# A change to a kernel

A Trainium2 kernel in raw Bass. Each change is traced through the code before it is run; then its result is given, and at the end why.

## The inputs

From the reference program:

~~~python
D_MODEL = 2048
BATCH = 1
SEQ = 256
DEPTH = 2
D_FOURIER = D_MODEL // 2
FOURIER_GROUPS = 8
FOURIER_GROUP_DIM = D_FOURIER // FOURIER_GROUPS
V_HEAD_DIM = 128
D_ATTN = D_MODEL // 2
N_HEADS = D_ATTN // V_HEAD_DIM
QK_NOPE_DIM = 128
QK_ROPE_DIM = 64
QK_HEAD_DIM = QK_NOPE_DIM + QK_ROPE_DIM
Q_LORA_RANK = D_MODEL // 4
KV_LORA_RANK = D_MODEL // 8
D_MIX = D_FOURIER + D_ATTN
IN_SPLITS = (D_FOURIER, D_FOURIER, Q_LORA_RANK, KV_LORA_RANK, QK_ROPE_DIM, D_ATTN)
D_IN = sum(IN_SPLITS)
ROPE_THETA = 10000.0
Q_BLOCK = 128
NORM_EPS = 1e-6
DEEPNORM_ALPHA = (2 * DEPTH) ** 0.25
DEEPNORM_BETA = (8 * DEPTH) ** -0.25
EPS = 1e-6
POOL_WINDOWS = (2, 4, 8, 16)
POOL_GROUPS = len(POOL_WINDOWS)
POOL_WIDTH = D_MODEL // 2
POOL_GC = POOL_WIDTH // POOL_GROUPS
DSA_HEADS = 16
DSA_HEAD_DIM = 64
DSA_WIDTH = DSA_HEADS * DSA_HEAD_DIM
IDX_HEADS = 16
IDX_DIM = 64
DSA_MAX_TOPK = 256
SWA_Q_HEADS = 32
SWA_KV_HEADS = 4
SWA_HEAD_DIM = 64
SWA_WIDTH = SWA_Q_HEADS * SWA_HEAD_DIM
def setup_inputs(seed=0):
    out = dict(first_inputs(seed))
    for name, value in second_inputs(seed + 1).items():
        if name != "x":
            out[name + "_2"] = value
    return out
def setup_inputs(seed=0):
    import zlib
    import numpy as np
    out = dict(_drawn_inputs(seed))
    spreads = {}
    factors = {'b_ada': 4.751,
     'q_norm': 8.0,
     'w_q_b': 3.031,
     'kv_norm': 8.0,
     'even_norm_2': 3.85,
     'even_pool_scale_2': 8.0,
     'even_q_gain_2': 8.0,
     'even_k_gain_2': 8.0,
     'odd_norm_2': 8.0,
     'odd_q_gain_2': 8.0,
     'odd_k_gain_2': 8.0,
     'odd_sinks_2': 34.63}
    for name, (base, spread) in spreads.items():
        noise = np.random.default_rng([zlib.crc32(name.encode()), seed]).standard_normal(out[name].shape)
        drawn = base * np.exp(spread * noise) if base else spread * noise
        out[name] = jnp.asarray(drawn.astype(out[name].dtype))
    for name, factor in factors.items():
        out[name] = (out[name] * factor).astype(out[name].dtype)
    return out
~~~

## The kernel

This version passes the check below. Parts that the changes do not touch are left out, as marked.

~~~python
import math
from collections import Counter
from contextlib import ExitStack
import numpy as np
import concourse.bass as bass
from concourse import mybir
F32 = mybir.dt.float32
F32R = mybir.dt.float32r
I32 = mybir.dt.int32
ALU = mybir.AluOpType
ACT = mybir.ActivationFunctionType
AX = mybir.AxisListType
D = 2048
S = 256
KT = D // 128
# ... lines 16 to 21 left out
NSTG = 9
EXTRA = 9
NSPLIT = 4
# ... lines 25 to 27 left out
QT, QR, KN, VV, KR, UU, PP, PT, LAT, FM = 0, 2048, 3072, 5120, 7168, 7424, 9472, 10496, 11520, 13056
RAW, SQ = 3072, 4608
# ... lines 30 to 33 left out
PLACE = dict(qn=16, kvn=24, ps=28, en=36, on=52, even_q_gain_2=68, even_k_gain_2=69, odd_q_gain_2=70, odd_k_gain_2=71)
# ... lines 35 to 37 left out
        self.free = [(b, ()) for b in bufs]
    def get(self):
        return self.free.pop(0)
    def put(self, b, *signals):
        self.free.append((b, signals))
class Plan:
# ... lines 44 to 47 left out
        self.jobs = []
        self.banks = Free([0, 1])
        self.pairs = Free([0, 1, 2])
        self.tmps = Free([0, 1])
        self.his = Free(range(NSPLIT))
# ... lines 53 to 73 left out
        self.ar = ()
        self.mm_last = self.ln_in = self.later = self.pool_mm = self.toep = None
        self.ss = None
    def tick(self, name, by=1):
        self.count[name] += by
        return (name, self.count[name])
    def step(self, kind, **s):
        self.order.append((kind, s))
        return s
# ... lines 83 to 118 left out
    def prep(self, job):
        slot, free = self.stgs.get()
        while not self.starting and slot >= NSTG:
            self.retired.extend(free)
            slot, free = self.stgs.get()
        job["slot"] = slot
        ld = self.tick(f"landed{slot}", 16 * len(job["src"]))
        job["ld"] = ld
        self.step("load", slot=slot, src=job["src"], free=free)
        if job["mode"] == "split":
            hi, hfree = self.his.get()
            job["hi"] = hi
            a, b = self.tick("hi"), self.tick("lo")
            self.step("split", slot=slot, n=job["n"], hi=hi, ld=ld, hfree=hfree, hi_done=a)
            job["split"] = b
        elif job["mode"] == "ada":
            job["dve"](job)
    def run(self):
        n = len(self.jobs)
        held, weights = [], 0
        for i in range(n + AHEAD):
            job = self.jobs[i] if i < n else dict(mode=None)
            fill = job["mode"] in ("split", "raw", None)
            if weights == AHEAD and fill:
                j = next(x for x in held if x["mode"] in ("split", "raw"))
                if j.get("first"):
                    j["first"]()
            if i < n:
                if job.get("last_chunk"):
                    self.starting = False
                self.prep(job)
                held.append(job)
            weights += fill
            if 2 <= i < n + 2 and self.jobs[i - 2]["mode"] == "pe":
                self.jobs[i - 2]["mm"](self.jobs[i - 2])
            while weights > AHEAD or self.starting and len(held) > AHEAD:
                j = held.pop(0)
                if j.get("pre"):
                    j["pre"]()
                if j.get("mm") and j["mode"] != "pe":
# ... lines 159 to 161 left out
                if j["mode"] in ("split", "raw"):
# ... lines 163 to 165 left out
    def group(self, cols, units, post, pre=None, late=None):
        g = {}
        n = sum(c[2] for c in cols)
        for q in range(8):
            src, at = [], 0
            for (w, c0, m) in cols:
                src.append((at, m, w, 2 * q, c0))
                at += m
            def body(job, q=q):
                if q == 0:
                    g["pair"], g["free"] = self.pairs.get()
                tok = self.tick("mm")
                self.step("mm", q=q, pair=g["pair"], free=g["free"] if q == 0 else (), split=job["split"],
                          hi=job["hi"], slot=job["slot"], units=units, h=[self.h[2 * q], self.h[2 * q + 1]],
                          h_hi=[self.h_hi[2 * q], self.h_hi[2 * q + 1]] if job.get("fresh") else None)
                self.his.put(job["hi"], tok)
                self.stgs.put(job["slot"], tok)
                g["mm"] = tok
                self.mm_last = tok
# ... lines 185 to 189 left out
                    self.pair_put(g["pair"], *free)
            self.jobs.append(dict(mode="split", src=src, n=n, mm=body, pre=pre if q == 0 else late if q == 3 else None,
                                  post=done if q == 7 else None))
    def direct(self, nk, src, units, base, post, Tk, pre=None):
        g = {}
        nq = nk // 2
        for q in range(nq):
            def body(job, q=q):
                free = ()
# ... lines 199 to 212 stand in the diff
        per = 1024 // n
        for q in range(KT // per):
            def body(job, q=q):
                free = ()
                if q == 0:
                    st["a"], free = self.accs.get()
                    st["t"] = [None, None]
                prev = list(st["t"])
                for i in range(per):
                    st["t"][i] = self.tick("ada")
                self.step("ada", slot=job["slot"], per=per, n=n, q=q, a=st["a"], free=free, prev=prev, ld=job["ld"])
                self.stgs.put(job["slot"], st["t"][per - 1])
            def fin():
                f = c0 // 128
                acc = st["t"][per - 1]
                mm = None
                if c0 < 2 * D:
# ... lines 230 to 232 left out
                    self.step("ada_col", bank=b, free=fr, n=n, per=per, a=st["a"], acc=acc, mm=mm, f=f, o=48 * l + f,
                              add=c0 >= D, mod_free=self.mod_free)
                    for g in range(n // 512):
                        self.mod[l, c0 // 512 + g] = u
                    self.banks.put(b, u)
                else:
                    for g in range(n // 512):
                        b, fr = self.now(self.banks)
                        mm, u = self.tick("ada_mm"), self.tick("gate_row")
                        gg = c0 // 512 + g - 8
# ... lines 243 to 247 left out
            src = (0, n, f"w_ada{l}", per * q, c0)
            out.append(dict(mode="ada", src=[src], n=n, dve=body, post=fin if q == KT // per - 1 else None))
        return out
    def ada_pe(self, g):
        st, out = {}, []
        for q in range(KT // 2):
            for half in range(2):
                def body(job, q=q, half=half):
                    if half == 0:
                        st["shift"] = job
# ... lines 258 to 262 left out
                    self.step("adap", q=q, bank=st["bank"], free=st["free"] if q == 0 else (),
                              slots=[other["slot"], job["slot"]], ld=[other["ld"], job["ld"]])
                    self.stgs.put(other["slot"], mm)
                    self.stgs.put(job["slot"], mm)
                    st["mm"] = mm
                    if q == KT // 2 - 1:
# ... lines 269 to 272 left out
                src = (0, 512, "w_ada0", 2 * q, half * D + g * 512)
                out.append(dict(mode="pe", src=[src], n=512, mm=body))
# ... lines 275 to 282 left out
    def transposed(self, how, l, qs):
        for q in qs:
# ... lines 285 to 288 left out
            a, hh, c = self.tick("tr_even" if q % 2 == 0 else "tr_odd"), self.tick("h_hi"), self.tick("h_lo")
            self.h_hi[2 * q] = self.h_hi[2 * q + 1] = hh
            need = [t for k in (2 * q, 2 * q + 1) for t in (self.mod[l, 4 + k // 4], self.mod[l, k // 4])] if how == "mod" else []
            self.step("trans", q=q, how=how, bank=b, free=fr, src=toks, mm=mm, tmp=i, tfree=ifree, need=need, aff=a,
                      hh=hh, h_free=self.h_free)
# ... lines 294 to 311 left out
    def post_norm(self, l):
        tk = [self.tick("post_norm") for _ in range(4)]
        s = dict(l=l, ln=self.ln_in, x=self.x[1, 3], mv=self.small(4), v=self.small(2), y=self.small(2), t=self.small(2),
                 z_free=self.z_free, out=tk)
# ... lines 316 to 322 left out
        self.ar = (tk[3],)
# ... lines 324 to 344 left out
    def y_split(self, qs, last):
        c = None
        for q in qs:
            hh, c = self.tick("h_hi"), self.tick("h_lo")
# ... lines 349 to 353 left out
        self.pbuf.free = [f for f in self.pbuf.free if f[0] != 3]
        self.later()
        c = self.y_split((6, 7), None)
        self.z_free = c
# ... lines 358 to 396 left out
    def mla(self, l):
        w = f"w_in{l}"
        Tk, arf = {}, []
# ... lines 400 to 403 left out
        def raw_post(first, n):
            def post(pair, mm):
                free = []
                if l == 0 and first == 0:
                    arf.extend(self.retired)
                    arf.extend(t for slot, toks in self.stgs.free for t in toks if slot >= NSTG)
                for b in range(n):
                    c, a = self.tick("raw"), self.tick("raw_sq")
                    self.step("raw_out", pair=pair, b=b, o=(first + b) * S, mm=mm, free=tuple(arf), raw=c)
                    Tk["sq", first + b], Tk["raw", first + b] = a, c
                    free += [c]
                if first == 4:
                    a = self.tick("kr_out")
                    self.step("kr_out", pair=pair, mm=mm, free=tuple(arf))
                    free.append(a)
# ... lines 419 to 435 left out
        def latents():
# ... lines 437 to 444 left out
            ry = self.tick("lat_y")
            yield
            i, ifree = yield from self.take(self.tmps)
            d = self.tick("lat_diag")
            self.step("lat_diag", tmp=i, tfree=ifree, y=y, ry=ry)
            yield
            yield
            yield
            m2 = self.tick("lat_bc")
# ... lines 454 to 463 stand in the diff
        def u_post(j):
            def post(pair, mm):
                a = self.tick("u_out")
                self.step("u_out", pair=pair, mm=mm, j=j, free=tuple(arf))
                Tk["u", j] = a
                for g in range(4 * j, 4 * j + 4):
                    self.start(fourier(g))
                return [a]
            return post
# ... lines 473 to 503 left out
        def need_lat():
            self.drain(lambda: "lat" in Tk and "kr" in Tk)
# ... lines 506 to 515 left out
        def q_src(q, g):
            at, out = 0, []
            for o, n in ((0, 128), (192, 128), (128, 64), (320, 64)):
                out.append((at, n, f"w_q_b{l}", 2 * q, g * 384 + o))
                at += n
            return out
        for g in range(4):
            self.direct(4, lambda q, g=g: q_src(q, g), UQ, 0, q_post(g), Tk, pre=need_lat)
        def kv_post(g):
            def post(pair, mm):
                a, c = self.tick("k_out"), self.tick("v_out")
                self.step("kv_out", pair=pair, mm=mm, g=g, free=tuple(arf), lat=Tk["lat"])
# ... lines 528 to 534 left out
        for g in range(4):
            self.direct(2, lambda q, g=g: [(0, 512, f"w_kv_b{l}", 2 * q, g * 512)], UKV, 4, kv_post(g), Tk)
# ... lines 537 to 587 left out
    def softmax_heads(self, kind, h, Tk, qtok, ktok, ttok, rq, mask, zb):
# ... lines 589 to 591 left out
        mm = self.tick("sm_mm")
        self.step("sm_mm", layer=kind, h=h, banks=[b0, b1], free=[f0, f1], q=qtok, k=ktok)
        yield
        L, nm, nmx, ss, es, ex, d = ([None, None] for _ in range(7))
# ... lines 596 to 627 left out
        mm = self.tick("sv_mm")
# ... lines 629 to 638 left out
        mm = None
# ... lines 640 to 662 left out
    def k_norm(self, parts, sq, raw, gq, gk, Tk, second=False):
# ... lines 664 to 692 left out
    def even(self):
        w = "even_w_in"
        Tk, arf = {}, []
# ... lines 696 to 727 left out
        def scores():
            last = None
            while ("k", 0) not in Tk or "iw" not in Tk:
                yield
            for h in range(0, 16, 2):
# ... lines 733 to 736 left out
                L, a = [None, None], [None, None]
# ... lines 738 to 743 left out
                for n in range(2):
# ... lines 745 to 747 left out
                    last = c
# ... lines 749 to 806 left out
        Tk, arf, tm = {}, [], {}
# ... lines 808 to 843 left out
    def interleave(self, n0, extra, n1, some):
        body = self.jobs[n0:]
# ... lines 846 to 875 left out
    def whole(self):
# ... lines 877 to 879 left out
        first, rest = self.jobs[0:24], self.jobs[24:]
# ... lines 881 to 916 left out
        self.jobs[6]["pre"] = setup_bias
        self.jobs[14]["pre"] = setup
        n0 = len(self.jobs)
        self.jobs.extend(rest)
        self.w_out(0, "w_out0")
        ex = []
        for c0 in (2 * D, 2 * D + 1024):
            ex += self.ada(0, c0, 1024)
        for c0 in (0, 1024, D, D + 1024):
            ex += self.ada(1, c0, 1024)
# ... lines 927 to 933 left out
        for c0 in (2 * D, 2 * D + 1024):
            ex += self.ada(1, c0, 1024)
# ... lines 936 to 950 left out
def unit(kind, bk, off, c0, n=128, t=0):
    return dict(kind=kind, bk=bk, off=off, c0=c0, n=n, t=t)
# ... lines 953 to 960 left out
    def wait_ge(self, signal):
        if signal is None:
            return
        name, v = signal
        if self.passed.get(name, 0) < v:
            self.passed[name] = v
            self.eng.wait_ge(SEM[name], v)
# ... lines 968 to 970 left out
SEM = {}
def build(nc, A):
    with ExitStack() as ctx:
        def sb(name, shape, dt=F32):
            return ctx.enter_context(nc.sbuf_tensor(name, shape, dt))
# ... lines 976 to 980 left out
        SEM.clear()
        for n in names:
            SEM[n] = ctx.enter_context(nc.semaphore(n))
        with ExitStack() as same:
            stg = [same.enter_context(nc.sbuf_tensor(f"stg{i}", [128, 2, 512], F32)) for i in range(NSTG)]
            AR = same.enter_context(nc.sbuf_tensor("AR", [128, 14080], F32))
        wlo = [sb(f"wlo{i}", [128, 2, 512], F32R) for i in range(NSTG)]
        ARL = sb("ARL", [128, 14080], F32R)
        whi = [sb(f"whi{i}", [128, 2, 512], F32R) for i in range(NSPLIT)]
# ... lines 990 to 996 stand in the diff
        for whole, tiles in ((AR, stg), (ARL, wlo)):
            tiles += [whole[:, 3072 + i * 1024:4096 + i * 1024].rearrange("p (k n) -> p k n", k=2) for i in range(EXTRA)]
        RX = sb("RX", [128, 768])
        CZ = RX[:, 0:512].rearrange("p (k n) -> p k n", k=16)
        IDN = sb("IDN", [128, 128])
        ONE = sb("ONE", [128, 128])
        ROT = sb("ROT", [128, 128])
        SWP = sb("SWP", [128, 128])
        HLF = sb("HLF", [128, 192])
        TRI = sb("TRI", [128, 128])
        COS = sb("COS", [128, S])
        SIN = sb("SIN", [128, S])
        CSS = sb("CSS", [128, 2, 256])
        CF = sb("CF", [128, 2, 128])
        ROWS = sb("ROWS", [80, 128])
        VEC = sb("VEC", [128, 80])
        BRW = sb("BRW", [96, 128])
        BCL = sb("BCL", [128, 96])
        CA = sb("CA", [128, 16])
        MOD = sb("MOD", [128, 32])
        IB = sb("IB", [128, 3])
        INVF, BLK = IB[:, 0:1], IB[:, 1:3]
        STA = sb("STA", [128, 2, 4, 6])
        SM = sb("SM", [128, 512])
        RIW = sb("RIW", [128, 144])
        SNK = sb("SNK", [128, 32])
        SS2 = sb("SS2", [128, 8])
        PM = [ctx.enter_context(nc.psum_tensor(f"PM{i}", [128, 512], F32)) for i in range(4)]
        PB = [ctx.enter_context(nc.psum_tensor(f"PB{i}", [128, 512], F32)) for i in range(4)]
        PM += PB[2:4]
        scr = nc.dram_tensor("r_scratch", [64, 384], F32, kind="Internal").ap()
        cst = A["consts"]
        XN = Z[:, :, :].rearrange("p k s -> p (k s)").rearrange("p (t n) -> p t n", t=2)
# ... lines 1030 to 1035 left out
        def ar(o, n):
            return AR[:, o:o + n]
        def sm(o, n):
            return SM[:, o:o + n]
        def bcast(ap, n):
            return bass.AP(ap.tensor, ap.offset, [list(ap.ap[0]), [0, n]])
# ... lines 1042 to 1045 left out
        def staged(s, i):
            t = stg[s["slot"]]
            return t[:, i, :] if s["per"] == 2 else t[:, :, :].rearrange("p k n -> p (k n)")
        def pbuf(i):
            return RX[:, 0:512] if i == 2 else ar(LAT if i == 3 else PP + 512 * i, 512)
# ... lines 1051 to 1069 left out
        def sync(e):
# ... lines 1071 to 1075 left out
            for kind, s in plan.order:
                if kind == "load":
                    slot = s["slot"]
                    q.wait_all(s["free"])
                    for (at, n, w, k, c0) in s["src"]:
                        if n <= 512:
                            dst = stg[slot][:, :, at:at + n]
                            src = weights[w][k * 128:(k + 2) * 128, c0:c0 + n].rearrange("(k p) n -> p k n", p=128)
                        else:
                            dst = stg[slot][:, :, :].rearrange("p k n -> p (k n)")
                            src = weights[w][k * 128:(k + 1) * 128, c0:c0 + n]
                        e.dma_start(dst, src).then_inc(SEM[f"landed{slot}"], 16)
            q.wait_ge(("out_landed", 128))
            q.wait_ge(("scr_landed", 32))
        def gpsimd(e):
            q = Queue(e)
            e.dma_start(BRW[:, :], A["b_ada"].rearrange("l (b p) -> (l b) p", p=128)).then_inc(SEM["brw_landed"], 16)
            for dst, src in (
# ... lines 1094 to 1097 left out
                e.dma_start(dst, src).then_inc(SEM["const_landed"], 16)
            for place, n, src in (("qn", 8, A["q_norm"]), ("kvn", 4, A["kv_norm"]), ("ps", 8, A["even_pool_scale_2"]),
                                  ("en", 16, A["even_norm_2"]), ("on", 16, A["odd_norm_2"])):
                at = PLACE[place]
                e.dma_start(ROWS[at:at + n, :], src.rearrange("l (b p) -> (l b) p", p=128)).then_inc(SEM["rows_landed"], 16)
            for name in ("even_q_gain_2", "even_k_gain_2", "odd_q_gain_2", "odd_k_gain_2"):
                at = PLACE[name]
                for h in range(2):
                    src = cst[0:1, 4608:4672] if name.startswith("even") and h == 0 else A[name]
                    e.dma_start(ROWS[at:at + 1, 64 * h:64 * h + 64], src).then_inc(SEM["rows_landed"], 16)
            e.dma_start(AR[0:1, 512:768].bitcast(I32), A["positions"]).then_inc(SEM["pos_landed"], 16)
            e.dma_start(AR[0:32, 384:416], A["rel_bias_2"]).then_inc(SEM["rel_landed"], 16)
            e.dma_start(SNK[:, :], bass.AP(A["odd_sinks_2"].tensor, 0, [[0, 128], [1, 32]])).then_inc(SEM["rel_landed"], 16)
            def toeplitz(dst, h0, n):
                src = bass.AP(scr.tensor, h0 * 384, [[1, 128], [384, n], [1, 256]])
                e.dma_start(dst.rearrange("p (h j) -> p h j", h=n), src).then_inc(SEM["toep_landed"], 16)
            for kind, s in plan.order:
# ... lines 1115 to 1123 left out
                elif kind == "ln_load":
                    q.wait_ge(s["scores"])
                    for o, v in ((0, A["ln_g"]), (D, A["ln_b"])):
                        src = bass.AP(v.tensor, s["l"] * D, [[0, 128], [1, D]])
                        e.dma_start(ar(o, D), src).then_inc(SEM["ln_landed"], 16)
# ... lines 1129 to 1147 left out
        def tensor(e):
# ... lines 1149 to 1151 left out
            def mm(out, l, r, start, stop):
                return e.matmul(out, l, r, start=start, stop=stop, skip_group_check=True)
            for kind, s in plan.order:
                if "bank" in s and kind != "setup":
                    B = PB[s["bank"]]
                if kind == "mm":
                    q.wait_all(s["free"])
                    q.wait_ge(s["split"])
                    H, L = whi[s["hi"]], wlo[s["slot"]]
                    ins = None
                    for kk in range(2) if s["h_hi"] else ():
                        k = 2 * s["q"] + kk
                        q.wait_ge(s["h_hi"][kk])
                        opened = set()
                        for u in s["units"]:
                            b = PM[2 * s["pair"] + u["bk"]]
                            first = k == 0 and u["bk"] not in opened
                            opened.add(u["bk"])
                            for W in (H, L):
                                w = W[:, kk, u["c0"]:u["c0"] + u["n"]]
                                if u["kind"] == "A":
                                    mm(b[0:u["n"], u["off"]:u["off"] + S], w, Hh[:, k, :], first and W is H, False)
                                else:
                                    tk = slice(u["t"] * 128, u["t"] * 128 + 128)
                                    mm(b[:, u["off"]:u["off"] + u["n"]], Hh[:, k, tk], w, first and W is H, False)
                    for kk in range(2) if s["h_hi"] else ():
                        k = 2 * s["q"] + kk
                        q.wait_ge(s["h"][kk])
                        for u in s["units"]:
                            b = PM[2 * s["pair"] + u["bk"]]
                            w = H[:, kk, u["c0"]:u["c0"] + u["n"]]
                            if u["kind"] == "A":
                                ins = mm(b[0:u["n"], u["off"]:u["off"] + S], w, Hl[:, k, :], False, k == KT - 1)
                            else:
                                tk = slice(u["t"] * 128, u["t"] * 128 + 128)
                                ins = mm(b[:, u["off"]:u["off"] + u["n"]], Hl[:, k, tk], w, False, k == KT - 1)
                    for kk in () if s["h_hi"] else range(2):
                        k = 2 * s["q"] + kk
                        q.wait_ge(s["h"][kk])
                        opened = set()
                        for u in s["units"]:
                            b = PM[2 * s["pair"] + u["bk"]]
                            first = k == 0 and u["bk"] not in opened
                            opened.add(u["bk"])
                            wh, wl = (W[:, kk, u["c0"]:u["c0"] + u["n"]] for W in (H, L))
                            if u["kind"] == "A":
                                out = b[0:u["n"], u["off"]:u["off"] + S]
                                mm(out, wh, Hh[:, k, :], first, False)
                                mm(out, wh, Hl[:, k, :], False, False)
                                ins = mm(out, wl, Hh[:, k, :], False, k == KT - 1)
                            else:
                                out = b[:, u["off"]:u["off"] + u["n"]]
                                tk = slice(u["t"] * 128, u["t"] * 128 + 128)
                                mm(out, Hh[:, k, tk], wh, first, False)
                                mm(out, Hh[:, k, tk], wl, False, False)
                                ins = mm(out, Hl[:, k, tk], wh, False, k == KT - 1)
# ... lines 1208 to 1216 stand in the diff
                        opened = set()
                        for u in s["units"]:
# ... lines 1219 to 1232 stand in the diff
                    q.wait_ge(("cz", 1))
                    for half in range(2):
                        q.wait_ge(s["ld"][half])
                    for i in range(2):
                        k = 2 * s["q"] + i
                        for half in range(2):
                            o = 64 * half + 32 * i
                            ins = mm(B[o:o + 32, :], CZ[:, k, :], stg[s["slots"][half]][:, i, :], s["q"] == 0, s["q"] == KT // 2 - 1)
                    ins.then_inc(SEM["adap_mm"], 1)
                elif kind == "adap_col":
# ... lines 1243 to 1245 left out
                    x = acc_of(dict(a=s["a"], n=512), 0)
# ... lines 1247 to 1288 left out
                elif kind == "trans":
                    q.wait_all(s["free"])
                    q.wait_ge(c_in)
                    for kk in range(2):
                        for t in range(2):
                            k = 2 * s["q"] + kk
                            q.wait_ge(s["src"][t])
                            ins = e.transpose(B[:, kk * S + t * 128:kk * S + t * 128 + 128],
# ... lines 1297 to 1303 left out
                elif kind == "lat_sum":
# ... lines 1305 to 1307 left out
                    for (first, nb, col) in ((0, 4, 0), (4, 2, 2)):
                        for t in range(2):
                            for k in range(nb):
                                q.wait_ge(s["sq"][first + k])
                                ins = mm(B[:, col + t:col + t + 1], ar(SQ + (first + k) * S + t * 128, 128), ONE[:, 0:1],
# ... lines 1313 to 1393 left out
                elif kind == "smt_mm":
                    q.wait_ge(s["d"])
                    q.wait_all(s["free"])
                    L = rbuf(s["buf"])
# ... lines 1398 to 1462 left out
        def scalar(e):
# ... lines 1464 to 1466 left out
            def act(out, x, f=ACT.Copy, **k):
                return e.activation(out, x, f, **k)
            for kind, s in plan.order:
# ... lines 1470 to 1473 left out
                if kind == "split":
                    q.wait_ge(s["ld"])
                    q.wait_all(s["hfree"])
                    n = s["n"]
                    act(whi[s["hi"]][:, :, 0:n], stg[s["slot"]][:, :, 0:n]).then_inc(SEM["hi"], 1)
                elif kind == "adap_out":
                    q.wait_ge(s["mm"])
                    q.wait_all(s["free"])
                    act(acc_of(dict(a=s["a"], n=512), 0), B[:, :]).then_inc(SEM["adap_out"], 1)
# ... lines 1483 to 1491 left out
                elif kind == "trans":
                    if s["q"] % 2:
# ... lines 1494 to 1496 left out
                        for kk in range(2):
                            k = 2 * s["q"] + kk
                            out, pin = TMP[s["tmp"]][:, kk * S:(kk + 1) * S], B[:, kk * S:(kk + 1) * S]
                            if s["how"] == "mod":
                                ins = act(out, pin, ACT.Identity, bias=MOD[:, k:k + 1], scale=MOD[:, 16 + k:17 + k])
                            else:
                                q.wait_ge(vec)
                                o = PLACE[s["how"]] + k
                                ins = act(out, pin, scale=VEC[:, o:o + 1])
                        ins.then_inc(SEM["tr_odd"], 1)
                    if s["q"] == 0:
# ... lines 1508 to 1510 left out
                        for k in range(2):
# ... lines 1512 to 1514 left out
                            else:
                                q.wait_ge(vec)
                                o = PLACE[s["how"]] + k
                                ins = act(Hh[:, k, :], pin, scale=VEC[:, o:o + 1])
# ... lines 1519 to 1523 left out
                elif kind == "xn":
                    cols = slice(512 * s["c"], 512 * s["c"] + 512)
                    q.wait_ge(s["ready"])
                    q.wait_ge(s["z_free"])
# ... lines 1528 to 1532 left out
                elif kind == "post_norm" and s["l"] == 0:
                    q.wait_ge(s["z_free"])
                    q.wait_ge(s["out"][1])
                    act(XN[:, 0, :], X[:, 0, :], accum_out=sm(s["sum"], 1)).then_inc(SEM["pn_sum"], 1)
                    q.wait_ge(s["summed"])
                    act(sm(s["nm"], 1), sm(s["sum"], 1), scale=-1.0 / D).then_inc(SEM["pn_mean"], 1)
                    q.wait_ge(s["mean"])
                    act(XN[:, 0, :], X[:, 0, :], ACT.Square, bias=sm(s["nm"], 1), accum_out=sm(s["sq"], 1)).then_inc(SEM["pn_sq"], 1)
                elif kind == "post_norm":
                    q.wait_ge(s["z_free"])
# ... lines 1543 to 1550 left out
                elif kind == "y_split":
                    sl = slice(2 * s["q"], 2 * s["q"] + 2)
                    q.wait_all(s["y"])
                    q.wait_ge(s["last"])
                    act(Hh[:, sl, :], Z[:, sl, :]).then_inc(SEM["h_hi"], 1)
                elif kind == "out" and s["l"] == 2:
                    t, g = s["t"], s["g"]
                    q.wait_ge(s["done"])
                    q.wait_all(s["tfree"])
                    act(TMP[s["tmp"]][:, :], X[:, t, g * 512:(g + 1) * 512], ACT.Square,
                        accum_out=SS2[:, 4 * t + g:4 * t + g + 1]).then_inc(SEM["sumsq"], 1)
# ... lines 1562 to 1567 stand in the diff
                    act(ar(KR, S), P1[:, 0:S]).then_inc(SEM["kr_out"], 1)
                elif kind == "u_out":
                    q.wait_ge(s["mm"])
                    q.wait_all(s["free"])
                    for t in range(2):
                        ins = act(ar(UU + t * 1024 + s["j"] * 512, 512), (P0, P1)[t][:, :])
                    ins.then_inc(SEM["u_out"], 1)
                elif kind == "fs":
                    q.wait_ge(s["mm"])
# ... lines 1577 to 1582 left out
                elif kind == "fw":
                    q.wait_ge(s["mm"])
                    q.wait_ge(s["zw"])
                    act(Z[:, s["g"], 0:129], B[:, 0:129]).then_inc(SEM["fw"], 1)
# ... lines 1587 to 1592 left out
                elif kind == "kv_out":
                    q.wait_ge(s["mm"])
                    q.wait_all(s["free"])
                    q.wait_ge(s["lat"])
# ... lines 1597 to 1610 left out
                elif kind == "av":
                    q.wait_ge(s["mm"])
                    q.wait_ge(s["zw"])
                    act(Z[:, 8 + s["h"], :], B[:, 0:S]).then_inc(SEM["av"], 1)
                elif kind == "sm_exp":
                    q.wait_ge(s["nmx"])
                    L = rbuf(s["buf"])
                    for (o, n, t) in ((0, 128, 0), (128, 256, 1)):
                        ins = act(L[:, o:o + n], L[:, o:o + n], ACT.Exp, bias=sm(s["nm"] + t, 1), accum_out=sm(s["ss"] + t, 1))
# ... lines 1620 to 1627 left out
                elif kind == "sv":
                    q.wait_ge(s["mm"])
                    q.wait_ge(s["zw"])
                    act(Z[:, s["zb"], :], B[:, 0:S]).then_inc(SEM["sv"], 1)
                elif kind == "qsq":
                    q.wait_ge(s["q"])
                    q.wait_all(s["bfree"])
                    act(ar(SQ2 + s["buf"] * 512, S), ar(s["src"], S), ACT.Square).then_inc(SEM["qsq"], 1)
# ... lines 1636 to 1673 left out
        def vector(e):
# ... lines 1675 to 1680 left out
            def stt(out, in0, scalar, in1, op0, op1):
                return e.scalar_tensor_tensor(out=out, in0=in0, scalar=scalar, in1=in1, op0=op0, op1=op1)
            def rsqrt(v, y, t, ready, last="ve"):
                q.wait_ge(ready)
                a = seen(e.tensor_scalar(y.bitcast(I32), v.bitcast(I32), -0.5, 1597463007.0, ALU.mult, ALU.add))
                for i in range(3):
# ... lines 1687 to 1692 left out
                    if i == 2 and last != "ve":
                        ins.then_inc(SEM[last], 1)
# ... lines 1695 to 1705 left out
            def setup(s):
                b1, b2, b3 = (PB[b] for b in s["bank"])
                q.wait_ge(("set_mm", 1))
                e.tensor_copy(VEC[:, 0:NV], b1[:, 0:NV]).then_inc(SEM["vec"], 1)
# ... lines 1710 to 1742 left out
            for kind, s in plan.order:
# ... lines 1744 to 1747 left out
                if kind == "split":
                    n = s["n"]
                    q.wait_ge(s["hi_done"])
                    q.wait_ge(s["ld"])
                    e.tensor_tensor(wlo[s["slot"]][:, :, 0:n], stg[s["slot"]][:, :, 0:n], whi[s["hi"]][:, :, 0:n].bitcast(F32),
                                    ALU.subtract).then_inc(SEM["lo"], 1)
                elif kind == "ada":
                    q.wait_ge(s["ld"])
# ... lines 1756 to 1790 left out
                elif kind == "trans":
                    T = TMP[s["tmp"]]
                    if s["q"] % 2 == 0:
                        q.wait_ge(s["mm"])
                        if s["q"] == 0:
                            q.wait_ge(s["hh"])
# ... lines 1797 to 1809 left out
                    q.wait_ge(s["hh"])
                    q.wait_ge(s["aff"])
                    q.wait_ge(s["h_free"])
                    e.tensor_tensor(Hl[:, sl, :], two(T[:, :]), Hh[:, sl, :].bitcast(F32), ALU.subtract).then_inc(SEM["h_lo"], 1)
                elif kind == "ln":
# ... lines 1815 to 1831 left out
                    stt(sm(s["nb"], 1), mv[:, 2:3], -1.0, y[:, 1:2], ALU.mult, ALU.mult).then_inc(SEM["nb"], 1)
# ... lines 1833 to 1840 left out
                elif kind == "xn":
# ... lines 1842 to 1844 left out
                    q.wait_ge(s["z_free"])
                    if s["how"] == "rms":
                        ins = e.tensor_scalar(out, x, y, None, ALU.mult)
                    elif s["nm"] is None:
                        ins = e.tensor_scalar(out, x, sm(s["mv"], 1), y, ALU.subtract, ALU.mult)
# ... lines 1850 to 1852 left out
                elif kind == "post_norm":
# ... lines 1854 to 1856 left out
                    for t in range(2):
                        q.wait_ge(a)
                        b = seen(stt(X[:, t, :], X[:, t, :], mv[:, 2 * t:2 * t + 1], ar(0, D), ALU.subtract, ALU.mult))
                        q.wait_ge(b)
                        for o in (0, 1024):
                            x = X[:, t, o:o + 1024]
                            stt(x, x, y[:, t:t + 1], ar(D + o, 1024), ALU.mult, ALU.add).then_inc(SEM["post_norm"], 1)
                elif kind == "gate":
                    pb, T, b0 = (P0, P1)[s["j"]], TMP[s["tmp"]], s["b0"]
                    zz = Z[:, b0:b0 + 2, :].rearrange("p k n -> p (k n)")
                    q.wait_ge(s["th"])
                    stt(T[:, :], T[:, :], 1.0, pb[:, :], ALU.add, ALU.mult).then_inc(SEM["gate_in"], 1)
                    q.wait_ge(s["pr"])
                    q.wait_all(s["z"])
                    stt(zz, T[:, :], 0.5, zz, ALU.mult, ALU.mult).then_inc(SEM["gate_y"], 1)
                elif kind == "y_split":
                    sl = slice(2 * s["q"], 2 * s["q"] + 2)
                    q.wait_ge(s["hh"])
                    q.wait_ge(s["last"])
                    q.wait_all(s["y"])
                    e.tensor_tensor(Hl[:, sl, :], Z[:, sl, :], Hh[:, sl, :].bitcast(F32), ALU.subtract).then_inc(SEM["h_lo"], 1)
                elif kind == "out":
# ... lines 1879 to 1881 left out
                    if s["l"] < 2:
# ... lines 1883 to 1888 left out
                        stt(x, x, ALPHA, T[:, :], ALU.mult, ALU.add).then_inc(SEM["out_x"], 1)
                        q.wait_ge(s["sum"])
# ... lines 1891 to 1893 left out
                elif kind == "raw_out":
# ... lines 1895 to 1897 left out
                    e.tensor_copy(ar(RAW + s["o"], S), (P0, P1)[b // 2][:, (b % 2) * S:(b % 2 + 1) * S]).then_inc(SEM["raw"], 1)
# ... lines 1899 to 1917 left out
                    q.wait_ge(const)
                    q.wait_all(s["tfree"])
                    for c in range(4):
                        ins = e.tensor_scalar(TMP[s["tmp"]][:, c * 128:(c + 1) * 128], IDN[:, :], y[:, c:c + 1], None, ALU.mult)
                    ins.then_inc(SEM["lat_diag"], 1)
                elif kind == "lat":
                    q.wait_ge(s["mm"])
                    q.wait_ge(vec)
                    for k in range(6):
# ... lines 1927 to 1934 stand in the diff
                    a = seen(e.tensor_tensor(Z[:, g, 129:256], Z[:, g, 127:0:-1], B[:, 255:128:-1], ALU.subtract))
                    q.wait_ge(a)
                    e.tensor_tensor(Z[:, g, 1:128], Z[:, g, 1:128], B[:, 129:256], ALU.add).then_inc(SEM["fw_z"], 1)
                elif kind == "q_out":
                    q.wait_ge(s["mm"])
                    q.wait_all(s["free"])
                    e.tensor_copy(ar(QR + s["g"] * S, S), P1[:, 0:S]).then_inc(SEM["qr_out"], 1)
                elif kind == "kv_out":
                    q.wait_ge(s["mm"])
                    q.wait_all(s["free"])
                    q.wait_ge(s["lat"])
# ... lines 1946 to 1961 left out
                elif kind == "sm_max":
                    h, layer, L = s["h"], s["layer"], rbuf(s["buf"])
# ... lines 1964 to 1968 left out
                    for (o, n, t, j0) in ((0, 128, 0, 128), (128, 256, 1, 0)):
                        ins = stt(L[:, o:o + n], B[:, o:o + n], rinv_of(layer, h, t), tr[:, j0:j0 + n], ALU.mult, ALU.add)
# ... lines 1971 to 1973 left out
                    if s["mask"]:
                        q.wait_ge(a)
                        q.wait_ge(s["mask"])
                        a = seen(e.tensor_tensor(L, L, ar(MSK, 384), ALU.add))
                    q.wait_ge(a)
                    a = seen(e.tensor_reduce(m, L.rearrange("p (k n) -> p k n", k=3), AX.X, ALU.max))
# ... lines 1980 to 1989 left out
                elif kind == "sm_prob":
                    L, ss = rbuf(s["buf"]), sm(s["ss"], 2)
# ... lines 1992 to 1997 left out
                    for (o, n, t) in ((0, 128, 0), (128, 256, 1)):
                        ins = e.tensor_scalar(L[:, o:o + n], L[:, o:o + n], sm(s["ri"] + t, 1), None, ALU.mult)
# ... lines 2000 to 2025 left out
                elif kind == "kn":
                    k, g1, g2 = ar(s["ko"], S), s["g1"], s["g2"]
                    q.wait_ge(s["mm"])
                    q.wait_ge(s["raw"])
# ... lines 2030 to 2032 left out
                    e.tensor_scalar(k, k, VEC[:, g2:g2 + 1], None, ALU.mult).then_inc(SEM["kn"], 1)
# ... lines 2034 to 2043 left out
                elif kind == "idx_acc":
                    h, L, acc = s["h"], rbuf(s["buf"]), ar(SCO, 384)
                    q.wait_ge(s["a"])
                    q.wait_ge(s["iw"])
                    q.wait_ge(s["last"])
# ... lines 2049 to 2056 left out
                elif kind == "top_tri":
                    q.wait_ge(s["last"])
# ... lines 2059 to 2164 left out
~~~

## The check

Each version is built for the chip and then run in the instruction-level simulator with its race detector on. The run must end, and the outputs must be finite and agree with the reference within bounds. A version can fail by a data race, a semaphore race, a deadlock, NaN or inf, wrong values, a read of memory that it has not written, or a refusal by the build. The simulator fills memory that was never written with NaN and refuses most reads of bytes that still belong to an earlier tile.

## Change 1, to the kernel above

~~~diff
--- before.py
+++ after.py
@@ -199,14 +199,15 @@
                 if q == 0:
                     g["pair"], free = self.pairs.get()
                 tok = self.tick("mm")
-                self.step("direct", q=q, nk=nk, pair=g["pair"], free=free, ld=job["ld"], lat=Tk["lat"], slot=job["slot"],
-                          units=units, base=base)
+                self.step("direct", q=q, nk=nk, pair=g["pair"], free=free, split=job["split"], lat=Tk["lat"], hi=job["hi"],
+                          slot=job["slot"], units=units, base=base)
+                self.his.put(job["hi"], tok)
                 self.stgs.put(job["slot"], tok)
                 g["mm"] = tok
             def done():
                 free = post(g["pair"], g["mm"])
                 self.pair_put(g["pair"], *free)
-            self.jobs.append(dict(mode="raw", src=src(q), n=src(q)[0][1], mm=body, pre=pre if q == 0 else None,
+            self.jobs.append(dict(mode="split", src=src(q), n=src(q)[0][1], mm=body, pre=pre if q == 0 else None,
                                   post=done if q == nq - 1 else None))
     def ada(self, l, c0, n):
         st, out = {}, []
@@ -454,10 +455,10 @@
             self.step("lat_bc", bank=b, tmp=i, d=d)
             self.tmps.put(i, m2)
             yield
-            self.step("lat", l=l, bank=b, mm=m2, raw=[Tk["raw", k] for k in range(6)])
-            c = self.tick("lat")
-            self.banks.put(b, c)
-            Tk["lat"] = c
+            a, hh = self.tick("lat", 6), self.tick("lat_hi", 6)
+            self.step("lat", l=l, bank=b, mm=m2, raw=[Tk["raw", k] for k in range(6)], lat=a, hh=hh, z_free=self.z_free)
+            self.banks.put(b, a)
+            Tk["lat"] = self.tick("lat_lo", 2)
         self.group([(w, 2048, 512)], A4, raw_post(0, 4))
         self.group([(w, 2560, 320), (w, 2816, 64)], [unit("A", 0, 0, 0), unit("A", 0, S, 128), unit("A", 1, 0, 256)],
                    raw_post(4, 2))
@@ -990,7 +991,9 @@
         X = sb("X", [128, 2, D])
         Hh = sb("Hh", [128, KT, S], F32R)
         Hl = sb("Hl", [128, KT, S], F32R)
-        Z = sb("Z", [128, KT, S])
+        with ExitStack() as same:
+            Z = same.enter_context(nc.sbuf_tensor("Z", [128, KT, S], F32))
+        ZL = sb("ZL", [128, KT, S], F32R)
         GT = sb("GT", [128, D])
         AC = sb("AC", [128, D])
         TMP = [sb(f"TMP{i}", [128, 512]) for i in range(2)]
@@ -1208,9 +1211,9 @@
                     ins.then_inc(SEM["mm"], 1)
                 elif kind == "direct":
                     q.wait_all(s["free"])
-                    q.wait_ge(s["ld"])
+                    q.wait_ge(s["split"])
                     q.wait_ge(s["lat"])
-                    W = stg[s["slot"]]
+                    H, L = whi[s["hi"]], wlo[s["slot"]]
                     ins = None
                     for kk in range(2):
                         k = 2 * s["q"] + kk
@@ -1219,14 +1222,21 @@
                             b = PM[2 * s["pair"] + u["bk"]]
                             first = k == 0 and u["bk"] not in opened
                             opened.add(u["bk"])
-                            x = ar(LAT + (s["base"] + k) * S, S)
-                            a = W[:, kk, u["c0"]:u["c0"] + 128]
+                            at = s["base"] + k
+                            xh, xl = ARL[:, LAT + at * S:LAT + (at + 1) * S], ZL[:, 10 + at, :]
+                            wh, wl = (W[:, kk, u["c0"]:u["c0"] + 128] for W in (H, L))
+                            out = b[:, u["off"]:u["off"] + 256]
+                            last = k == s["nk"] - 1
                             if u["kind"] == "A":
-                                ins = mm(b[:, u["off"]:u["off"] + S], a, x, first, k == s["nk"] - 1)
+                                mm(out, wh, xh, first, False)
+                                mm(out, wh, xl, False, False)
+                                ins = mm(out, wl, xh, False, last)
                             else:
-                                a = bass.AP(a.tensor, a.offset, [list(a.ap[0]), [256, 2], [1, 128]])
-                                ins = mm(b[:, u["off"]:u["off"] + 256], x[:, u["t"] * 128:u["t"] * 128 + 128], a,
-                                         first, k == s["nk"] - 1)
+                                wh, wl = (bass.AP(a.tensor, a.offset, [list(a.ap[0]), [256, 2], [1, 128]]) for a in (wh, wl))
+                                xh, xl = (x[:, u["t"] * 128:u["t"] * 128 + 128] for x in (xh, xl))
+                                mm(out, xh, wh, first, False)
+                                mm(out, xh, wl, False, False)
+                                ins = mm(out, xl, wh, False, last)
                     ins.then_inc(SEM["mm"], 1)
                 elif kind == "adap":
                     q.wait_all(s["free"])
@@ -1562,6 +1572,10 @@
                 elif kind == "raw_out":
                     q.wait_ge(s["raw"])
                     act(ar(SQ + s["o"], S), ar(RAW + s["o"], S), ACT.Square).then_inc(SEM["raw_sq"], 1)
+                elif kind == "lat":
+                    for k in range(6):
+                        q.wait_ge((s["lat"][0], s["lat"][1] - 5 + k))
+                        act(ARL[:, LAT + k * S:LAT + (k + 1) * S], ar(RAW + k * S, S)).then_inc(SEM["lat_hi"], 1)
                 elif kind == "kr_out":
                     q.wait_ge(s["mm"])
                     q.wait_all(s["free"])
@@ -1927,8 +1941,15 @@
                         g = PLACE["qn"] + 4 * s["l"] + k if k < 4 else PLACE["kvn"] + 2 * s["l"] + k - 4
                         o = 0 if k < 4 else S
                         q.wait_ge(s["raw"][k])
-                        ins = stt(ar(LAT + k * S, S), ar(RAW + k * S, S), VEC[:, g:g + 1], B[:, o:o + S], ALU.mult, ALU.mult)
-                    ins.then_inc(SEM["lat"], 1)
+                        stt(ar(RAW + k * S, S), ar(RAW + k * S, S), VEC[:, g:g + 1], B[:, o:o + S], ALU.mult, ALU.mult).then_inc(
+                            SEM["lat"], 1)
+                    q.wait_ge(s["lat"])
+                    q.wait_ge(s["z_free"])
+                    for k, n in ((0, 4), (4, 2)):
+                        q.wait_ge((s["hh"][0], s["hh"][1] - (2 if k == 0 else 0)))
+                        e.tensor_tensor(ZL[:, 10 + k:10 + k + n, :], ar(RAW + k * S, n * S).rearrange("p (k s) -> p k s", k=n),
+                                        ARL[:, LAT + k * S:LAT + (k + n) * S].bitcast(F32).rearrange("p (k s) -> p k s", k=n),
+                                        ALU.subtract).then_inc(SEM["lat_lo"], 1)
                 elif kind == "fw":
                     g = s["g"]
                     q.wait_ge(s["fw"])
~~~

### Trace

1. The hunks, in order.
   - `direct`: jobs go from mode `raw` to `split`. Each takes a `whi` buffer, passes `split`/`hi` to its step and puts the buffer back with its `mm` token. `n=src(q)[0][1]` is kept.
   - `latents`: `lat` now ticks 6, with new `lat_hi` (6) and `lat_lo` (2). `Tk["lat"]` becomes the `lat_lo` token, and `z_free` is passed.
   - `Z` is allocated in a closed stack, then `ZL` (F32R, same shape).
   - Tensor `direct`: waits on `split` and does three F32R products from `ARL` LAT, `ZL[:, 10+at]`, `whi` and `wlo`.
   - Scalar `lat` (new): rounds RAW into `ARL` LAT, six times.
   - Vector `lat`: scales RAW in place (6 increments), then writes residuals into `ZL` (2 increments).

2. Allocation. `Z` takes 16 x 256 x 4 = 16384 bytes, its stack closes, and `ZL` of equal size follows at once. This is the form by which `stg`/`AR` share bytes with `wlo`/`ARL`. Space does not grow. `ZL[:, 10..15]` is therefore `Z[:, 10..15]`.

3. Semaphore arithmetic for `lat`, first layer. `tick("lat", 6)` gives ("lat", 6). Scalar waits for 6-5+k = 1, 2, ..., 6, and the six `stt` each add 1. `hh` = ("lat_hi", 6): vector waits for 4 before the residual of blocks 0..3, and for 6 before blocks 4..5. `lat_lo` reaches 2. In a second layer the targets are 7..12, 10, 12 and 4. Each semaphore is raised by one engine only. Does the ping-pong deadlock? Vector's six scalings wait only on earlier steps, scalar waits on those scalings, and vector's residuals wait on scalar and `z_free`. There is no cycle.

4. In-place RAW. Could vector overwrite RAW while scalar's `raw_sq` still reads it? `lat_sum` waits each `s["sq"][first + k]`, `lat_bc` follows through `lat_diag`, and vector's `lat` waits for `s["mm"]`. The reads are finished. Vector reads its own scaled RAW only after `q.wait_ge(s["lat"])`, which covers the same-engine read-after-write that the Trainium skill warns about in its VectorE page. KN (3072..5120) later overwrites RAW. `kv_out` waits for `Tk["lat"]`, now `lat_lo`=2, which comes after every `lat_hi` read and both residual reads. That closes.

5. LAT bytes. `ARL[:, 11520:13056]` is exactly 6 x 256. It overlaps extra staging slot 8 (11264..12288). `raw_out` carries `free=tuple(arf)`, the retired slots' tokens. Its vector wait is in a left-out line, but scalar `lat` follows vector `lat`, the engine that wrote LAT before. PE waits for `lat_lo`, and vector passed `lat_hi` = 6 before it, so the rounded half is ordered too.

6. `ZL` lifetime. Blocks 10..13 hold the q latents and 14..15 the kv latents. `av` writes `Z[:, 8 + s["h"], :]`. Heads 0 and 1 hit 8 and 9, heads 2..5 hit 10..13, and heads 6, 7 hit 14, 15. The q directs are appended ahead of all kv directs. Does a head start before its k and v? A head that has its k has a PE `mm` behind every q direct. Heads 6 and 7 need the last kv group, g=3, the last reader of 14 and 15. Matmuls complete in program order, as the tensor engine page states, so `av`'s wait covers those reads. `fw` writes only g = 0..7. Vector's first write waits for `z_free`, as `xn` does.

7. `whi` count. There are four `his` buffers. `run` prepares a job, then pops while `weights > AHEAD`, and raw and split both count as `fill`. The value of AHEAD is left out, but a run of split jobs already holds the same maximum number. Each direct body puts its buffer back with its token, and the next `split` waits for `hfree`. No starvation follows.

8. Matmul shapes. For kv, `wh` is 128 columns at `c0`, rebuilt as `[256, 2], [1, 128]`, which gives 256 columns inside 512. The output is `b[:, off:off+256]`. For kind A, 256 columns equal S. `first` clears once per bank at k = 0, and the later products accumulate. F32R operands on both sides have the form used in `mm`.

9. Which columns does `split` actually split? Scalar: `act(whi[s["hi"]][:, :, 0:n], stg[s["slot"]][:, :, 0:n])`. Vector: `wlo[...][:, :, 0:n]` from the same range. `n` is `job["n"]`, and `direct` sets it to `src(q)[0][1]`, the width of the first source piece only.
   - kv: `[(0, 512, ...)]`, so n = 512. All columns are split.
   - q: `q_src` returns pieces (0,128), (128,128), (256,64), (320,64). The total is 384, yet `[0][1]` = 128.

   In mode `raw` nothing printed used `n`, since `prep` reads it only for `split`. By contrast `group` uses the sum `n = sum(c[2] for c in cols)`.

10. First q job, g = 0, q = 0. The DMA lands 384 columns per k block in `stg[slot]`. `whi[hi][:, :, 0:128]` gets the rounded weights and `wlo[slot][:, :, 0:128]` the residual. `whi` columns 128..383 keep what an earlier job split there. The `group` jobs with 512 and 384 columns wrote those columns, so they are finite and written. `wlo[slot]` columns 128..383 still hold the full weight, because those bytes are `stg[slot]`'s.

11. Effect. UQ is in left-out lines, but the 384 loaded columns hold the second head's nope part (128..255) and both rope parts (256..383), and `q_out` copies a separate bank, `P1[:, 0:S]`, into QR. So the units must read columns above 127. There the sum is `stale*xh + stale*xl + w*xh`: roughly the right product plus the latent times unrelated `w_in` weights. The middle job (g = 2, q = 0) and the last (g = 3, q = 1) have the same n = 128. All groups are affected, in both layers if both run.

12. Does this show as something other than values? The stale `whi` columns were written long before and are ordered by the `hi`/`lo` waits. The next writer of the buffer waits for `hfree`. The DMA bytes in `wlo` are ordered because vector waited for `ld` before `lo`. The data are finite and softmax subtracts its maximum, so NaN is unlikely. Whether the builder traces rounding of F32R operands through aliased bytes is not printed. `wlo` has rounding writers under its own name.

13. Weighing. The hand-offs of `lat`, `ZL` and `whi` close by steps 3 to 8. The certain fault is the split width: 128 of 384 columns for every `w_q_b` job. Rope queries and every odd head's nope queries would carry an added term, the latent times unrelated `w_in` weights, which changes the attention probabilities and the outputs. The forecast is a run that ends with finite values outside the bounds. A small remainder goes to an F32R refusal or a race in left-out lines.

Verdict before the run: it gives wrong values (chance of passing: 4 in 100).

### Result

The version read memory that it had not written, or went out of bounds.

~~~text
RuntimeError: Attempt to read data for sbuf tensor wlo8 (id: 24) accessed memory that's potentially conflicting with
  - stg8 (line 986, 
~~~

## Trying a fix

Steps 9 and 10 of the trace found this fault. The cut message names `wlo8` (id 24) as read and `stg8`, line 986, as the conflicting owner: columns 128 to 383 stay unsplit. The split width must be 384, the sum of the piece widths, as in `group`.

~~~diff
--- before.py
+++ after.py
@@ -208,5 +208,5 @@
                 free = post(g["pair"], g["mm"])
                 self.pair_put(g["pair"], *free)
-            self.jobs.append(dict(mode="split", src=src(q), n=src(q)[0][1], mm=body, pre=pre if q == 0 else None,
+            self.jobs.append(dict(mode="split", src=src(q), n=sum(c[1] for c in src(q)), mm=body, pre=pre if q == 0 else None,
                                   post=done if q == nq - 1 else None))
     def ada(self, l, c0, n):
~~~

Each `w_q_b` job now splits 128 + 128 + 64 + 64 = 384 columns, so `whi` and `wlo` hold every loaded column; the `w_kv_b` jobs keep 512. No count or space total moves. The remaining risk is a fault behind this one: a reader or writer of the shared `Z`/`ZL` or `AR`/`ARL` bytes in a left-out line. The printed hand-offs close, so a pass is likely. Chance of passing: 80 in 100.

The patched version passed the check.

The pass confirms the split width as the whole fault that this check meets in change 1. It does not show how a chip behaves, as the patched version was not run on one. The patch cures the fault, adds no order and gives up no part of the change. The kv jobs have a single piece of 512, and `group` already sums its widths, so no other printed place needs mending.

## Why change 1 failed

The deciding rule is the check's own: most reads of bytes that still belong to an earlier tile are refused, and this matmul's read is one of them. The units `UQ`, which choose the columns that the products read, are in left-out lines. That they reach above column 127 is inferred from the loaded pieces, and the refusal together with the pass at 384 bears it out. Before the change, mode `raw` protected these jobs: `direct` read the loaded weights under the name that the DMA wrote, and `n` was not used.

A chip would be harmed as well (not run): `whi` columns 128..383 keep another job's weights, and `wlo` there holds the full weight in place of a residual, so the products are wrong.

The trace in hindsight. Steps 9 to 11 reach the real cause. Step 12 goes wrong: "Does this show as something other than values?" is closed with "`wlo` has rounding writers under its own name". For this job's columns that holds for 0..127 only. Step 10 had already set down that columns 128..383 of `wlo` "still hold the full weight, because those bytes are `stg[slot]`'s", and the check states that most such reads are refused. Setting that sentence beside the check gives a refusal at the first matmul that reads such a column, before any output can be compared, so step 13 ranked the later symptom first. Ordering by `ld` and `lo` answers a race question, not an ownership question.

The "extra staging slot 8" of step 5 is rightly placed, but it is not the `stg8` of the message: counted from 0 among the extra tiles, it has index 17 after `NSTG = 9`.

To carry over. When a job that was read raw becomes a split one, check that the split covers every column that the products read. Here that takes the sum of all its source pieces. Where the two tile names share bytes, a column left unconverted and then read by a matmul under the converted name is a refused read in this simulator before it is a wrong value.
